# A change to a kernel

A Trainium2 kernel in raw Bass. Each change is traced through the code before it is run; then its result is given, and at the end why.

## The inputs

From the reference program:

~~~python
D_MODEL = 1024
BATCH = 1
SEQ = 256
DEPTH = 2
GRID_W = 64
ROPE_THETA = 10000.0
Q_BLOCK = 128
EPS = 1e-6
PLE_DIM = 256
MLA_HEADS = 8
MLA_Q_LORA = 256
MLA_KV_LORA = 128
MLA_NOPE = 64
MLA_ROPE = 32
MLA_V = 64
GLA_HEADS = 4
GLA_DK = 64
GLA_DV = 128
GLA_GATE_RANK = 16
GLA_GATE_NORM = 16.0
GLA_CHUNK = 64
GQA_HEADS = 16
GQA_KV_HEADS = 4
GQA_HEAD_DIM = 64
N_EXPERTS = 16
EC_CAPACITY_FACTOR = 2
EXPERT_FF = 1024
D_MIX = MLA_HEADS * MLA_V + GLA_HEADS * GLA_DV
EVEN_SPLITS = (MLA_Q_LORA, MLA_KV_LORA, MLA_ROPE,
               GLA_HEADS * GLA_DK, GLA_HEADS * GLA_DK, GLA_HEADS * GLA_DV,
               2 * GLA_GATE_RANK, GLA_HEADS * GLA_DV)
ODD_SPLITS = (GQA_HEADS * GQA_HEAD_DIM, GQA_KV_HEADS * GQA_HEAD_DIM, GQA_KV_HEADS * GQA_HEAD_DIM)
N_EVEN = (DEPTH + 1) // 2
N_ODD = DEPTH // 2
DEEPNORM_ALPHA = (2.0 * DEPTH) ** 0.25
DEEPNORM_BETA = (8.0 * DEPTH) ** -0.25
HEAD_DIM = 64
RET_HEADS = (3 * D_MODEL // 8) // HEAD_DIM
RET_CHUNK = 256
MOBA_TOPK = 3
def setup_inputs(seed=0):
    out = dict(first_inputs(seed))
    for name, value in second_inputs(seed + 1).items():
        if name != "x":
            out[name + "_2"] = value
    return out
def setup_inputs(seed=0):
    import zlib
    import numpy as np
    out = dict(_drawn_inputs(seed))
    spreads = {}
    factors = {'mla_q_norm': 8.0,
     'mla_kv_norm': 8.0,
     'gla_gate_w_fwd': 3.378,
     'gla_gate_b_fwd': 6.922,
     'gla_gate_w_bwd': 3.218,
     'gla_gate_b_bwd': 6.989,
     'gla_norm': 8.0,
     'gqa_q_norm': 8.0,
     'gqa_k_norm': 8.0,
     'ple_gate_b': 8.0,
     'ffn1_norm_2': 3.975,
     'conv_b_2': 2.946,
     'conv_ln_g_2': 28.35,
     'conv_ln_b_2': 26.001,
     'ffn2_norm_2': 5.069,
     'final_norm_2': 7.46,
     'mix_norm_2': 3.729}
    for name, (base, spread) in spreads.items():
        noise = np.random.default_rng([zlib.crc32(name.encode()), seed]).standard_normal(out[name].shape)
        drawn = base * np.exp(spread * noise) if base else spread * noise
        out[name] = __import__('jax').numpy.asarray(drawn.astype(out[name].dtype))
    for name, factor in factors.items():
        out[name] = (out[name] * factor).astype(out[name].dtype)
    return out
~~~

## The kernel

This version passes the check below. Parts that the changes do not touch are left out, as marked.

~~~python
import concourse.bass as bass
import concourse.mybir as mybir
import numpy as np
from concourse.alu_op_type import AluOpType as ALU
F32 = mybir.dt.float32
BF16 = mybir.dt.bfloat16
I32 = mybir.dt.int32
F32R = mybir.dt.float32r
ACT = mybir.ActivationFunctionType
AX = mybir.AxisListType.X
P = 128
SEQ = 256
TILES = SEQ // P
D = 1024
DC = D // P
DEPTH = 2
EPS = 1e-6
ALPHA = (2.0 * DEPTH) ** 0.25
BANK = 512
# ... lines 20 to 22 left out
GLA_HEADS, DK, DV, RANK, CHUNK = 4, 64, 128, 16, 64
# ... lines 24 to 40 left out
EXPERTS, FF, PLE_DIM = 16, 1024, 256
CAP = 2 * SEQ // EXPERTS
GATE_HALVES = 2
# ... lines 44 to 59 left out
    row = np.repeat(np.arange(SEQ // 64, dtype=np.float32), 64)
# ... lines 61 to 88 left out
class Signal:
    def __init__(self, nc, name):
        self.sem = nc.alloc_semaphore(name)
        self.base = 0
    def at(self, n):
        return self.base + n
    def advance(self, n):
        self.base += n
class Chain:
    def __init__(self, nc, name):
        self.sem = nc.alloc_semaphore(name)
        self.steps = 0
    def link(self, engine, instruction):
        self.steps += 1
        instruction.then_inc(self.sem, 1)
        engine.wait_ge(self.sem, self.steps)
class WeightStream:
# ... lines 106 to 113 left out
    def add(self, loads, index, n_loads=1):
# ... lines 115 to 123 left out
    def load(self, sp, u, index):
# ... lines 125 to 136 left out
def plan_weights(nc, stream, t):
# ... lines 138 to 174 left out
    def ffn(which, layer):
        wg, wu, wd = (t[f"ffn{which}_{k}_2"] for k in ("wg", "wu", "wd"))
        def up(slot, f0):
            halves = slot.rearrange("p (h c f) -> p h c f", h=2, c=DC)
            return [(halves[:, h], w[layer, :, bass.ds(f0, FG)].rearrange("(c p) f -> p c f", p=P))
                    for h, w in enumerate((wg, wu))]
        def down(slot, f0):
            return [(slot[:, 0:2 * D].rearrange("p (c n) -> p c n", c=2),
                     wd[layer, bass.ds(f0, FG), :].rearrange("(c p) n -> p c n", p=P))]
        for i in range(F_GROUPS):
            stream.add(up, i * FG, 2)
            stream.add(down, i * FG)
    for layer in range(DEPTH):
# ... lines 188 to 197 left out
    for layer in range(DEPTH):
# ... lines 199 to 204 left out
def build_program(nc, t, out):
# ... lines 206 to 215 left out
    ln_params = sb("ln_params", 2, D)
    ident = sb("ident", P)
# ... lines 218 to 223 left out
    zeros_bf = sb("zeros_bf", BANK, dtype=BF16)
    half_power = sb("half_power", 32)
# ... lines 226 to 235 left out
    x_hi, x_lo = x_both[:, 0, :, :], x_both[:, 1, :, :]
# ... lines 237 to 240 left out
    PLE_IN_AT, NORM_ROWS_AT, REST_AT, LOOP_AT, ONE_HOT_AT, RANKS_AT, ROUTER_AT, SQUARES_AT = (
# ... lines 242 to 253 left out
    ps = nc.alloc_psum_tensor("psum", [P, 8, BANK], F32)
# ... lines 255 to 259 left out
    dve_chain, act_chain, pool_chain = (Chain(nc, n) for n in ("dve_chain", "act_chain", "pool_chain"))
# ... lines 261 to 267 left out
        def __init__(self, at=0):
# ... lines 269 to 289 left out
    def setup(block):
        @block.sync
        def _(sp):
            sp.dma_start(ident[:, :], t["c_ident"]).then_inc(setup_loaded.sem, 16)
            sp.dma_start(x[:, :, :], t["x"][0].rearrange("(a p) d -> p a d", p=P)).then_inc(setup_loaded.sem, 16)
        @block.gpsimd
        def _(pool):
            pool.memset(zeros_bf[:, :], 0.0).then_inc(zeros_made.sem, 1)
            pool_chain.link(pool, pool.memset(half_power[:, :], -0.5))
    def load_routers(sp):
        for layer in range(DEPTH):
# ... lines 301 to 307 left out
            sp.dma_start(dst, src, allow_slow_non_contiguous=True).then_inc(odd_loaded.sem, 16)
    def odd_constants_ready(engine):
        engine.wait_ge(odd_loaded.sem, 64)
    zeros_made = signal("zeros_made")
    SPARE_BANK = 7
    def idle_products(pe, n):
        for _ in range(n):
            pe.matmul(ps[:, SPARE_BANK, :], zeros_bf[:, 0:P], zeros_bf[:, :], start=True, stop=True)
    columns_made, gains_loaded = signal("columns_made"), signal("gains_loaded")
    x_written = signal("x_tiles_written")
    def column_steps(src, high, low, gain=None, rows_ready=None, idle=(0, 0, 0), before_turns=None,
                     spare_bank_free=None, banks=(0, 1, 2, 3)):
        turned, kept = signal("columns_turned"), signal("columns_high_kept")
        def place(c, a):
            bank, at = (c // 2, c % 2) if gain is None else (2 * (c // 4) + c % 2, c // 2 % 2)
            return ps[:, banks[bank], at * SEQ + a * P:at * SEQ + (a + 1) * P]
        def chunk(c):
            return ps[:, banks[2 * (c // 4) + c % 2], c // 2 % 2 * SEQ:(c // 2 % 2 + 1) * SEQ]
        def turn(pe):
            if rows_ready is None:
                pe.wait_ge(zeros_made.sem, 1)
            if before_turns is not None:
                before_turns(pe)
            idle_products(pe, idle[0])
            setup_ready(pe)
            if gain is not None:
                order = list(x_order)
                for a, h in order:
                    if (a, h) == (1, 0):
                        idle_products(pe, idle[1])
                    half_ready(pe, a, h)
                    for c in (4 * h, 4 * h + 2, 4 * h + 1, 4 * h + 3):
                        last = pe.transpose(place(c, a), src[:, a, c * P:(c + 1) * P], ident[:, :])
                        if c // 2 % 2 and a == TILES - 1:
                            last.then_inc(turned.sem, 1)
                return
            for a in range(TILES):
                if a == TILES - 1 and idle[1]:
                    if spare_bank_free is not None:
                        spare_bank_free(pe)
                    idle_products(pe, idle[1])
                if rows_ready is not None:
                    rows_ready(pe, a)
                for c in range(DC):
                    last = pe.transpose(place(c, a), src[:, a, c * P:(c + 1) * P], ident[:, :])
                    if c % 2 and a == TILES - 1:
                        last.then_inc(turned.sem, 1)
            idle_products(pe, idle[2])
        def keep_high(act, wanted=range(DC)):
            if gain is None:
                for b in range(DC // 2):
                    act.wait_ge(turned.sem, turned.at(b + 1))
                    act.copy(high[:, 2 * b:2 * b + 2, :],
                             ps[:, banks[b], :].rearrange("p (c q) -> p c q", c=2)).then_inc(kept.sem, 2)
# ... lines 362 to 368 left out
        def keep_low(dve, wanted=range(DC)):
            if gain is None:
                for b in range(DC // 2):
                    dve.wait_ge(kept.sem, kept.at(2 * b + 2))
                    both = slice(2 * b, 2 * b + 2)
                    dve.tensor_tensor(low[:, both, :], ps[:, banks[b], :].rearrange("p (c q) -> p c q", c=2),
                                      high[:, both, :].bitcast(F32), ALU.subtract).then_inc(columns_made.sem, 2)
                return
            for c in wanted:
                dve.wait_ge(kept.sem, kept.at(c + 1))
                dve.scalar_tensor_tensor(out=low[:, c, :], in0=chunk(c), scalar=gain[:, c:c + 1],
                                         in1=high[:, c, :].bitcast(F32), op0=ALU.mult,
                                         op1=ALU.subtract).then_inc(columns_made.sem, 1)
        return turn, keep_high, keep_low
    by_chunks_made = [False]
    def close_columns(by_chunks=False):
        signal("columns_turned").advance(DC // 2), signal("columns_high_kept").advance(DC)
        columns_made.advance(DC)
        by_chunks_made[0] = by_chunks
    def columns_ready(engine, c=DC - 1):
        if by_chunks_made[0] or c % 2 == 0 or c == DC - 1:
            made = c + 1 if by_chunks_made[0] else c // 2 * 2 + 2
            engine.wait_ge(columns_made.sem, columns_made.at(made - DC))
    def to_columns(block, src, high, low, first_high, load, first_low=None, rows_ready=None, cast_first=False,
                   idle=(0, 0, 0), before_turns=None, spare_bank_free=None):
        turn, keep_high, keep_low = column_steps(src, high, low, rows_ready=rows_ready, idle=idle,
                                                 before_turns=before_turns, spare_bank_free=spare_bank_free)
        @block.sync
        def _(sp):
            load(sp)
        @block.tensor
        def _(pe):
            turn(pe)
        @block.scalar
        def _(act):
            if cast_first:
                first_high(act)
            keep_high(act)
            if not cast_first:
                first_high(act)
        @block.vector
        def _(dve):
            if first_low is not None:
                first_low(dve)
            keep_low(dve)
        close_columns()
    class PartedProducts:
        def __init__(self, first, n, x_high, x_low, banks, parts=w_parts, freed=None,
                     x_made=None, tile_done=None, columns=None, after=None, halves_first=False):
# ... lines 418 to 427 left out
        def at(self, s, n):
            earlier = 0 if self.after is None or self.after.closed else self.after.units
            return s.at((1 if s is self.low else 2) * earlier + n)
# ... lines 431 to 443 left out
        def part_low(self, dve, i, half):
            k, src = self.order.index((i, half)), self.raw(i, half)
            dve.wait_ge(self.high.sem, self.at(self.high, k + 1))
            dve.tensor_tensor(self.w_lo[:, k % 2, 0:src.shape[-1]], src, self.w_hi[:, k % 2, 0:src.shape[-1]].bitcast(F32),
                              ALU.subtract).then_inc(self.low.sem if half == 0 else stream.used, 1)
        def first_high(self, act):
            self.part_high(act, 0, 0), self.part_high(act, 0, 1)
        def products(self, pe, i, only=None, between=None):
            width = self.width(i)
            for half in (range(2) if only is None else (only,)):
# ... lines 454 to 456 left out
                for w_part, x_parts in ((high, (self.x_high, self.x_low)), (low, (self.x_high,))):
                    if w_part is high:
                        pe.wait_ge(self.high.sem, self.at(self.high, place + 1))
                        if i == 0 and self.x_made is not None:
                            pe.wait_ge(self.x_made.sem, self.x_made.at(half + 1))
# ... lines 462 to 465 left out
                    for a in range(TILES):
                        k = TILES * i + a
                        bank = self.banks[k % len(self.banks)]
# ... lines 469 to 490 left out
    def projection(n, banks=(4, 5, 6, 7, 0, 1, 2, 3)):
        return PartedProducts(stream.taken, n, x_hi, x_lo, banks, freed=signal("projection_kept"))
    def project(block, job, dst, leading=0, extra=None, activated=None, more_loads=None):
        n, units, banks, freed = job.n, job.units, job.banks, job.freed
        stream.take(units)
        extra, activated = extra or {}, activated or {}
        nothing = lambda engine, k: None
# ... lines 498 to 508 left out
        def _(act):
            def keep(i):
                job.wait(act, i)
                n0 = i * BANK - leading if i * BANK >= leading else n - leading + i * BANK
                for a in range(TILES):
                    bank = ps[:, banks[(TILES * i + a) % len(banks)], 0:job.width(i)]
# ... lines 515 to 539 left out
    def inverse_root(pool, dst, sums, count):
        n = dst.shape[-1]
        pool_chain.link(pool, pool.tensor_scalar(dst, sums, 1.0 / count, EPS, ALU.mult, ALU.add))
        return pool.tensor_tensor(dst, dst, half_power[:, 0:n], ALU.pow)
    def rotate(engine, first, second, cos, sin, scratch, chain=dve_chain):
# ... lines 545 to 548 left out
        chain.link(engine, engine.tensor_tensor(sc, second, cos, ALU.mult))
        engine.tensor_tensor(first, fc, ss, ALU.subtract)
# ... lines 551 to 574 stand in the diff
        x_order[:] = order
        x_written.advance(2 * TILES)
    def half_ready(engine, a, h):
        engine.wait_ge(x_written.sem, x_written.at(x_order.index((a, h)) + 1 - 2 * TILES))
    def tile_ready(engine, a):
        half_ready(engine, a, 1)
    def part_mix(dve, half):
        chunks = slice(half * DC // 2, (half + 1) * DC // 2)
        dve_chain.link(dve, dve.tensor_copy(x_hi[:, chunks, :], mix_cols[:, chunks, :]))
        dve.tensor_tensor(mix_lo[:, chunks, :], mix_cols[:, chunks, :], x_hi[:, chunks, :].bitcast(F32),
                          ALU.subtract).then_inc(signal("mix_parts_made").sem, 1)
    def mix_products(job, first_parted=False):
# ... lines 587 to 597 left out
    def mix_out_norm(block, layer, attended=None, begun=None):
        wanted, got, first_tile = (signal(s) for s in ("root_wanted", "root_ready", "first_tile_summed"))
        job = begun or PartedProducts(stream.take(2), D, x_hi, mix_lo, range(4), x_made=signal("mix_parts_made"),
                                      tile_done=first_tile)
# ... lines 602 to 604 left out
        stats = stat[:, 0:32].rearrange("p (a k) -> p a k", a=TILES)
        @block.sync
        def _(sp):
            sp.wait_ge(job.x_made.sem, job.x_made.at(2))
# ... lines 609 to 634 left out
        def _(dve):
# ... lines 636 to 643 left out
            for h in range(2):
                cols = slice(h * BANK, (h + 1) * BANK)
                for a in range(TILES):
                    if (h, a) == (1, 0):
                        dve.wait_ge(first_tile.sem, first_tile.at(1))
                    else:
                        job.wait(dve, h)
# ... lines 651 to 664 stand in the diff
                  first_bank=0, turned_deep=2):
        deep = 4
        pairs = heads // 2
        nothing = lambda engine, step: None
# ... lines 669 to 678 left out
        def bank(h):
# ... lines 680 to 818 left out
    def even_mixer(block):
# ... lines 820 to 842 left out
        job = PartedProducts(first, EVEN_IN, x_hi, x_lo, (0, 1, 2, 3), freed=signal("projection_kept"), columns=EVEN_UNITS)
# ... lines 844 to 902 left out
        to_columns(block, x, x_hi, x_lo, job.first_high, load, idle=(10, 0, 12))
# ... lines 904 to 1185 left out
        for par, bank in ((1, 0), (0, 4)):
# ... lines 1187 to 1318 left out
        def _(act):
            def keep(i):
                job.wait(act, i)
                n0, w = EVEN_UNITS[i]
                for a in range(TILES):
                    bank = ps[:, (TILES * i + a) % 4, 0:w]
# ... lines 1325 to 1468 left out
    def odd_mixer(block):
# ... lines 1470 to 1482 left out
        job = projection(ODD_IN)
        kept = job.freed
        K0, V0 = GQA_HEADS * HD, (GQA_HEADS + KV_HEADS) * HD
        def load(sp):
            tile_ready(sp, 1)
            load_params(sp, (ln_params[:, 0, :], spread(t["ln1_g"][1])), (ln_params[:, 1, :], spread(t["ln1_b"][1])),
                        (causal, t["c_causal"]), (group_mean, t["c_group_mean"]))
        to_columns(block, x, x_hi, x_lo, lambda act: None, load, rows_ready=tile_ready, idle=(34, 6, 0))
        tables_gained, squared, summed, rooted, doubled, rotated, turned, placed = (signal(s) for s in (
            "rope_tables_gained", "squares_made", "squares_summed", "root_ready", "k_heads_doubled",
            "q_heads_rotated", "columns_turned", "q_columns_kept"))
        starts = [K0, 0, half_heads * HD]
# ... lines 1495 to 1506 left out
        def sum_heads(dve, g):
            n = TILES * count[g]
            dve.wait_ge(squared.sem, squared.at(g + 1))
            dve.tensor_reduce(stat_of(g, 0), squares[:, 0:n * HD].rearrange("p (h d) -> p h d", d=HD), AX,
                              ALU.add).then_inc(summed.sem, 1)
        def root_heads(pool, g):
            pool.wait_ge(summed.sem, summed.at(g + 1))
            root, n = stat_of(g, 64), TILES * count[g]
            a, b = (1.0 / HD, EPS) if g == 0 else (1.0, HD * EPS)
            pool_chain.link(pool, pool.tensor_scalar(root, stat_of(g, 0), a, b, ALU.mult, ALU.add))
            pool.tensor_tensor(root, root, half_power[:, 0:n], ALU.pow).then_inc(rooted.sem, 1)
# ... lines 1518 to 1542 left out
        def finish_keys(dve):
            dve_chain.link(dve, rotate_heads(dve, 0))
            dve.wait_ge(rooted.sem, rooted.at(1))
            root = stat_of(0, 64).rearrange("p (a h u) -> p a h u", a=TILES, u=1)
# ... lines 1547 to 1600 left out
        project(block, job, h, leading=2 * KV_HEADS * HD,
                extra={"tensor": heads_on_tensor, "scalar": heads_on_scalar, "vector": heads_on_vector, "gpsimd": heads_on_gpsimd})
# ... lines 1603 to 1678 left out
    def experts(block, layer, next_high, next_low=None):
# ... lines 1680 to 1688 left out
        rest = mem.take(TILES, D)
# ... lines 1690 to 1735 left out
        def keep_ple(act, i):
# ... lines 1737 to 1741 left out
            act.copy(rest[:, a, h * BANK:(h + 1) * BANK], ps[:, ple_banks[i], :]).then_inc(ple_vk.sem, 1)
# ... lines 1743 to 1745 left out
        def low_row(dve, a, half):
# ... lines 1747 to 1749 left out
            dve.tensor_tensor(by_chunks(rows_lo[:, a, :])[:, chunks], in_chunks(x[:, a, :])[:, :, chunks].rearrange("p q c -> p c q"),
                              by_chunks(rows_hi[:, a, :].bitcast(F32))[:, chunks], ALU.subtract).then_inc(rows_low.sem, 1)
# ... lines 1752 to 1759 left out
        def load(sp):
# ... lines 1761 to 1765 left out
        to_columns(block, x, gate_hi, gate_lo, before_columns, load,
                   rows_ready=tile_ready, cast_first=True, idle=(0, 6, 0), before_turns=ple_products,
                   spare_bank_free=lambda pe: pe.wait_ge(ple_vk.sem, ple_vk.at(1)))
# ... lines 1769 to 1782 left out
        biased, gated, ple_added = signal("ple_gates_biased"), signal("ple_gates_activated"), signal("ple_values_gated")
# ... lines 1784 to 1821 left out
        def down(pe, slot_unit, arrival, at, zeros=0):
# ... lines 1823 to 1842 left out
        def scatter(pe, at, back=back_now, partial=partial):
            pe.wait_ge(back_set.sem, at(back_set, 1))
            for h, part in enumerate((part_0, part_1)):
                pe.wait_ge(part.sem, at(part, 1))
                for a in range(TILES):
                    last = pe.matmul(ps[:, 2 * h + a, :], back[:, a * P:(a + 1) * P],
                                     partial[:, h * BANK:(h + 1) * BANK], start=False, stop=False,
                                     skip_group_check=True)
                last.then_inc(scattered.sem, 1)
        column_turned, column_high = signal("columns_turned"), signal("columns_high_kept")
        def column_bank(b):
# ... lines 1854 to 1868 left out
        def keep_low_columns(dve):
            for b in range(DC // 2):
                both = slice(2 * b, 2 * b + 2)
                dve.wait_ge(column_high.sem, column_high.at(2 * b + 2))
                dve.tensor_tensor(gate_lo[:, both, :], column_bank(b), gate_hi[:, both, :].bitcast(F32),
                                  ALU.subtract).then_inc(columns_made.sem, 2)
# ... lines 1875 to 1891 left out
        def activate(act, at, slot_unit, count, aside=False):
# ... lines 1893 to 1900 left out
        def keep_first(act, slot_unit, count, partial=partial):
            act.wait_ge(used, count(slot_unit + 6))
            act.copy(partial[:, 0:BANK], ps[:, 6, :]).then_inc(part_0.sem, 1)
# ... lines 1904 to 1910 left out
        def part_quarter_low(dve, h, q):
# ... lines 1912 to 1914 left out
            dve.tensor_tensor(low, quarter_raw(h, q), high.bitcast(F32),
                              ALU.subtract).then_inc(quarter_low.sem if q < QUARTERS - 1 else used, 1)
        def activate_gates(act, h):
            for a in range(TILES):
                act.wait_ge(biased.sem, biased.at(TILES * h + a + 1))
                act.activation(ps[:, 6 + a, :], ps[:, 6 + a, :], ACT.Sigmoid).then_inc(gated.sem, 1)
        def gate_values(dve, h):
            cols = slice(h * BANK, (h + 1) * BANK)
            dve.wait_ge(quarter_read.sem, quarter_read.at(QUARTERS * (h + 1)))
            for a in range(TILES):
                dve.tensor_tensor(ps[:, 6 + a, :], ps[:, 6 + a, :], bias[:, cols], ALU.add).then_inc(biased.sem, 1)
            for a in range(TILES):
# ... lines 1927 to 1937 stand in the diff
            dve.tensor_tensor(hidden, silu_g, ps[:, 5, 0:QW], ALU.mult).then_inc(hid.sem, 1)
        def keep_second(dve, slot_unit, count, partial=partial):
            dve.wait_ge(used, count(slot_unit + 6))
            dve.tensor_copy(partial[:, BANK:], ps[:, 7, :]).then_inc(part_1.sem, 1)
        def at_early(n):
            return lambda s, i: s.at(n + i)
        def at_looped(e, expert):
            return lambda s, i: e + s.at(expert + i)
# ... lines 1946 to 1949 left out
        def gather_first(pe):
            for part in (rows_hi, rows_lo):
                for a in range(TILES):
                    for c in range(DC):
                        if part is rows_lo and c % (DC // 2) == 0:
                            pe.wait_ge(rows_low.sem, rows_low.at(2 * a + c // (DC // 2) + 1))
                        last = pe.matmul(ps[:, FIRST_BANK, c * FIRST * CAP:(c + 1) * FIRST * CAP],
                                         part[:, a, c * P:(c + 1) * P], one_hot[:, a, 0:FIRST * CAP],
                                         start=part is rows_hi and a == 0 and c == 0,
                                         stop=part is rows_lo and a == TILES - 1, skip_group_check=True)
            last.then_inc(gathered.sem, 1)
        def gather(pe, chunks):
            pe.wait_ge(hot.sem, hot.at(2))
            for c in chunks:
                if c >= 4:
                    pe.wait_ge(kept.sem, kept.at(c - 3))
                for a in range(TILES):
                    for part in (rows_hi, rows_lo):
                        last = pe.matmul(ps[:, c % 4, :], part[:, a, c * P:(c + 1) * P], one_hot[:, a, :],
# ... lines 1969 to 1974 stand in the diff
                act.copy(picked_cols[:, c], ps[:, c % 4, :].rearrange("p (e s) -> p e s", e=EXPERTS)
                         ).then_inc(kept.sem, 1)
        def turn_first(pe):
            pe.wait_ge(four.sem, four.at(TILES))
            for i in range(FIRST):
                for a in range(TILES):
                    last = pe.transpose(ps[:, TURN_BANK, i * SEQ + a * P:i * SEQ + (a + 1) * P],
                                        first_four[:, i, a].rearrange("p j s -> p (j s)"), ident[:, :])
# ... lines 1983 to 2018 left out
        def _(sp):
# ... lines 2020 to 2040 left out
            for row, name in enumerate(("ln2_g", "ln2_b")):
                sp.dma_start(ln_params[:, row, :], spread(t[name][layer])).then_inc(norm_rows.sem, 16)
            stream.issue(sp)
        @block.tensor
        def _(pe):
# ... lines 2046 to 2089 left out
            for b in range(4):
                pe.matmul(ps[:, b, :], zeros_bf[:, 0:P], zeros_bf[:, :], start=True, stop=False,
                          skip_group_check=True)
# ... lines 2093 to 2105 stand in the diff
                    turn_columns(pe)
                if n < GATE_HALVES:
# ... lines 2108 to 2142 left out
        def _(dve):
# ... lines 2144 to 2151 left out
            dve.tensor_tensor(aff, lg, wide(top), ALU.subtract).then_inc(maxed.sem, 1)
# ... lines 2153 to 2165 left out
            dve.tensor_tensor_scan(rank[0:EXPERTS, :], ones[0:EXPERTS, :],
                                   chosen[0:EXPERTS, :], 0.0, ALU.mult, ALU.add).then_inc(ranked.sem, 1)
# ... lines 2168 to 2200 left out
        def _(pool):
            pool.memset(ones, 1.0).then_inc(ones_made.sem, 1)
            pool.wait_ge(router_high.sem, router_high.at(1))
            pool.tensor_tensor(router_lo[:, :, :], router, router_hi[:, :, :].bitcast(F32),
                               ALU.subtract).then_inc(router_low_kept.sem, 1)
# ... lines 2206 to 2220 left out
        for s in (logits, affs, turned, exped, logit_rows, logit_kept, router_high,
                  router_low_kept, maxed, ones_made):
            s.advance(1)
        ranked.advance(2), turned_back.advance(2)
        rows_high.advance(TILES), rows_low.advance(2 * TILES), hot.advance(2), four.advance(2 * TILES)
        ple_v.advance(3), ple_vk.advance(4)
        gathered.advance(DC + 1), kept.advance(DC), spread_s.advance(EXPERTS // 2), spread_kept.advance(EXPERTS // 2 - 1)
        norm_rows.advance(32), aside_used.advance(ASIDE)
        for s, parts in zip(aside_arrived, aside_places):
            s.advance(16 * len(parts))
# ... lines 2231 to 2237 stand in the diff
        wanted, got = signal("root_wanted"), signal("root_ready")
        stats = stat[:, 0:32].rearrange("p (a k) -> p a k", a=TILES)
        @block.vector
        def _(dve):
            dve.wait_ge(norm_rows.sem, norm_rows.at(0))
# ... lines 2243 to 2255 stand in the diff
        def _(act):
# ... lines 2257 to 2264 stand in the diff
    square_sums = stat[:, 112:112 + TILES].rearrange("p (a u) -> p a u", u=1)
    squared = signal("tiles_squared")
    def square_half(act, a, h, at=SQUARES_AT):
        half_ready(act, a, h)
        act.activation(Arena(at + a * D + h * BANK).take(BANK), x[:, a, h * BANK:(h + 1) * BANK], ACT.Square,
                       accum_out=half_sums[:, a, h:h + 1]).then_inc(squared.sem, 1)
    def tile_roots(pool):
        pool.wait_ge(squared.sem, squared.at(2 * TILES))
        pool_chain.link(pool, pool.tensor_tensor(square_sums, half_sums[:, :, 0:1], half_sums[:, :, 1:2], ALU.add))
        return inverse_root(pool, square_roots, square_sums.rearrange("p a u -> p (a u)"), D)
    def rms_columns(block, next_gains, banks, squares_at=SQUARES_AT, idle=(0, 0, 0), between_high=None,
                    between_low=None, more_params=()):
        rooted = signal("root_ready")
        turn, keep_high, keep_low = column_steps(x, x_hi, x_lo, gain=norm_cols, rows_ready=tile_ready, idle=idle,
                                                 banks=banks)
        @block.sync
        def _(sp):
            stream.issue(sp)
            if more_params:
                tile_ready(sp, 1)
                load_params(sp, *more_params)
        @block.tensor
        def _(pe):
            turn(pe)
        @block.scalar
        def _(act):
            order = list(x_order)
            if between_high is None:
                square_half(act, *order[0], squares_at), square_half(act, *order[1], squares_at)
                keep_high(act)
                square_half(act, *order[2], squares_at), square_half(act, *order[3], squares_at)
            else:
                keep_high(act)
                between_high(act)
                for a, h in order:
                    square_half(act, a, h, squares_at)
        @block.vector
        def _(dve):
            if between_low is None:
                keep_low(dve)
            else:
                keep_low(dve, range(DC // 2))
                between_low(dve)
                keep_low(dve, range(DC // 2, DC))
        @block.gpsimd
        def _(pool):
            tile_roots(pool).then_inc(rooted.sem, 1)
            pool.wait_ge(rooted.sem, rooted.at(1))
            pool.tensor_scalar(half_roots, square_roots, 0.5, None, ALU.mult).then_inc(rooted.sem, 1)
        rooted.advance(2), squared.advance(2 * TILES), gains_loaded.advance(16)
        close_columns(by_chunks=True)
        @block.sync
        def _(sp):
            if next_gains is not None:
                columns_ready(sp)
                load_gains(sp, next_gains)
# ... lines 2321 to 2325 left out
    def first_ffn_low(dve, after=0):
        high = signal("up_high_kept")
        dve.wait_ge(high.sem, high.at(after + 1))
        dve.tensor_tensor(up_lo[:, 0], ffn_up_weights(stream.taken)[:, :, :, 0:P], up_hi[:, 0].bitcast(F32),
                          ALU.subtract).then_inc(signal("up_low_kept").sem, 1)
    def ffn(block, next_gains, banks, next_high=None, next_low=None, idle=(0, 0, 0),
            squares_at=SQUARES_AT):
        mem = Arena(13312)
        silu_g = mem.take(2, SEQ)
        hidden = mem.take(2, SEQ)
        root_row = Arena(arena_size - SEQ).take(SEQ)
        steps_total = 2 * F_GROUPS
# ... lines 2338 to 2344 left out
        first_tile = signal("first_tile_summed")
# ... lines 2346 to 2353 left out
            return stream.slot(first + k // 2 * 2 + 1)[:, k % 2 * D:(k % 2 + 1) * D]
        def arrived(engine, u, r):
            value = stream.value[u]
            step = stream.value[u + WEIGHT_SLOTS] - value if u + WEIGHT_SLOTS < first + 2 * F_GROUPS else 0
            engine.wait_ge(stream.arrived[u % WEIGHT_SLOTS], shifted(r, step, value))
        rms_columns(block, next_gains, banks, squares_at, idle)
        stream.take(2 * F_GROUPS)
        assert stream.issued == first + WEIGHT_SLOTS
        def all_steps(engine, step, last, before_loop=None, between=None):
            step(0, 0)
            if between is not None:
# ... lines 2365 to 2386 left out
        def _(pe):
# ... lines 2388 to 2393 left out
            def clear_sums():
                pe.wait_ge(row_turned.sem, row_turned.at(2))
                for b in range(4):
                    pe.matmul(ps[:, b, :], zeros_bf[:, 0:P], zeros_bf[:, :], start=True, stop=False,
                              skip_group_check=True)
            def down(k, r):
# ... lines 2400 to 2405 left out
                for a, h in TILES_FIRST:
                    for x_part, w_part in ((hid_hi, down_hi), (hid_hi, down_lo), (hid_lo, down_hi)):
                        last = pe.matmul(ps[:, 2 * h + a, :], x_part[:, f, a * P:(a + 1) * P],
                                         w_part[:, f, h * BANK:(h + 1) * BANK], start=False, stop=False,
                                         skip_group_check=True)
                    if k == steps_total - 1 and (a, h) != (1, 1):
                        last.then_inc(first_tile.sem, 1)
# ... lines 2413 to 2473 left out
        def _(dve):
# ... lines 2475 to 2518 left out
            for k, (a, h) in enumerate(TILES_FIRST):
# ... lines 2520 to 2523 left out
                cols = slice(h * BANK, (h + 1) * BANK)
# ... lines 2525 to 2532 left out
    MIXER_BANKS = (2, 3) + ((0, 1, 2, 3) * len(MIX_UNITS))[0:TILES * (len(MIX_UNITS) - 1)]
# ... lines 2534 to 2536 left out
    def first_mixer_high(act):
        mixer_products().part_high(act, 0, 0)
    def second_mixer(block, layer):
# ... lines 2540 to 2562 left out
        gated, conv_turned, conv_kept, padded, tapped = (signal(s) for s in (
# ... lines 2564 to 2577 left out
        job = mixer_products()
        rms_columns(block, t["ffn2_norm_2"][layer], (4, 5, 6, 7), IN_2, between_high=lambda act: job.part_high(act, 0, 1),
                    between_low=lambda dve: job.part_low(dve, 0, 0), more_params=[
# ... lines 2581 to 2900 left out
        def _(act):
            def keep(i):
# ... lines 2903 to 2907 left out
                for a in range(TILES):
                    bank, root = ps[:, MIXER_BANKS[TILES * i + a], 0:w], square_roots[:, a:a + 1]
# ... lines 2910 to 3023 left out
    def mix_out(block, job):
        first_tile = signal("first_tile_summed")
# ... lines 3026 to 3033 left out
        def _(dve):
            part_mix(dve, 1)
            job.part_low(dve, 0, 1), job.part_low(dve, 1, 1)
            for h in range(2):
                if h == 1:
                    first_ffn_low(dve)
                for a in range(TILES):
                    if (h, a) == (1, 0):
                        dve.wait_ge(first_tile.sem, first_tile.at(1))
                    else:
                        job.wait(dve, h)
                    cols = slice(h * BANK, (h + 1) * BANK)
                    dve.tensor_tensor(x[:, a, cols], x[:, a, cols], ps[:, job.banks[2 * h + a], :],
                                      ALU.add).then_inc(x_written.sem, 1)
        job.close()
        job.x_made.advance(2), x_closed(HALVES_FIRST), first_tile.advance(1)
    def final_norm(block):
# ... lines 3051 to 3068 left out
        def _(dve):
            params_ready(dve)
            dve.wait_ge(rooted.sem, rooted.at(1))
            for a in range(TILES):
                dve.scalar_tensor_tensor(out=normed[:, a, :], in0=x[:, a, :], scalar=roots[:, a:a + 1],
                                         in1=ln_params[:, 0, :], op0=ALU.mult, op1=ALU.mult).then_inc(done.sem, 1)
# ... lines 3075 to 3078 left out
    with nc.Block() as block:
        out_job = even_mixer(block)
        mix_out_norm(block, 0, begun=out_job)
# ... lines 3082 to 3085 left out
        for layer in range(DEPTH):
            more = layer + 1 < DEPTH
            if layer:
                ffn(block, t["mix_norm_2"][layer], (6, 7, 0, 2), next_high=first_mixer_high)
            else:
                ffn(block, t["mix_norm_2"][layer], (0, 1, 2, 3), next_high=first_mixer_high, idle=(34, 6, 0))
            mix_out(block, second_mixer(block, layer))
            ffn(block, t["ffn1_norm_2"][layer + 1] if more else None, (2, 3, 6, 7),
                next_high=first_ffn_high if more else None, next_low=first_ffn_low if more else None, squares_at=MIX_LO_AT + DC * SEQ)
        final_norm(block)
INPUTS = ["x", "p", "w_in_even", "mla_q_norm", "w_uq", "mla_kv_norm", "w_ukv", "gla_gate_w_fwd", "gla_gate_b_fwd",
          "gla_gate_w_bwd", "gla_gate_b_bwd", "gla_norm", "w_in_odd", "gqa_q_norm", "gqa_k_norm", "w_o", "ln1_g",
          "ln1_b", "router_w", "w1", "w3", "w2", "ple_gate_w", "ple_gate_b", "ple_w", "ln2_g", "ln2_b",
          "positions_2", "ffn1_norm_2", "ffn1_wg_2", "ffn1_wu_2", "ffn1_wd_2", "mix_norm_2", "w_in_2", "conv_w_2",
# ... lines 3100 to 3113 left out
~~~

## The check

Each version is built for the chip and then run in the instruction-level simulator with its race detector on. The run must end, and the outputs must be finite and agree with the reference within bounds. A version can fail by a data race, a semaphore race, a deadlock, NaN or inf, wrong values, a read of memory that it has not written, or a refusal by the build. The simulator fills memory that was never written with NaN and refuses most reads of bytes that still belong to an earlier tile.

## Change 1, to the kernel above

~~~diff
--- before.py
+++ after.py
@@ -551,24 +551,25 @@
         return engine.tensor_tensor(second, fs, sc, ALU.add)
     def norm_stats(dve, y, stats, h, a):
         return dve.bn_stats(stats[:, a, 6 * h:6 * h + 6], y[:, a, h * BANK:(h + 1) * BANK])
-    def layer_norm_steps(dve, y, stats, wanted, got):
+    def layer_norm_tile(dve, stats, a, last, wanted):
+        dve_chain.link(dve, last)
+        dve.bn_aggr(stats[:, a, 12:14], stats[:, a, 0:12]).then_inc(wanted.sem, 1)
+    def layer_norm_steps(dve, source, y, stats, wanted, got):
+        by_halves = lambda row: row.rearrange("p (h d) -> p h d", h=2)
         for a in range(TILES):
-            last = dve.bn_aggr(stats[:, a, 12:14], stats[:, a, 0:12])
-        last.then_inc(wanted.sem, 1)
-        dve.wait_ge(wanted.sem, wanted.at(1))
-        for a in range(TILES):
-            dve_chain.link(dve, dve.scalar_tensor_tensor(out=y[:, a, :], in0=y[:, a, :], scalar=stats[:, a, 12:13],
-                                                         in1=ln_params[:, 0, :], op0=ALU.subtract, op1=ALU.mult))
-            if a == 0:
-                dve.wait_ge(got.sem, got.at(1))
+            dve.wait_ge(wanted.sem, wanted.at(a + 1))
+            dve_chain.link(dve, dve.scalar_tensor_tensor(out=by_halves(y[:, a, :]), in0=source(a),
+                                                         scalar=stats[:, a, 12:13], in1=by_halves(ln_params[:, 0, :]),
+                                                         op0=ALU.subtract, op1=ALU.mult))
+            dve.wait_ge(got.sem, got.at(a + 1))
             dve.scalar_tensor_tensor(out=x[:, a, :], in0=y[:, a, :], scalar=stats[:, a, 14:15],
                                      in1=ln_params[:, 1, :], op0=ALU.mult, op1=ALU.add).then_inc(x_written.sem, 2)
-    def layer_norm_root(pool, stats, wanted, got):
-        pool.wait_ge(wanted.sem, wanted.at(1))
-        root = stats[:, :, 14:15]
-        pool_chain.link(pool, pool.tensor_scalar(root, stats[:, :, 13:14], 1.0, EPS, ALU.mult, ALU.add))
-        pool.tensor_tensor(root, root, half_power[:, 0:TILES].rearrange("p (a u) -> p a u", u=1),
-                           ALU.pow).then_inc(got.sem, 1)
+    def layer_norm_roots(pool, stats, wanted, got):
+        for a in range(TILES):
+            pool.wait_ge(wanted.sem, wanted.at(a + 1))
+            root = stats[:, a, 14:15]
+            pool_chain.link(pool, pool.tensor_scalar(root, stats[:, a, 13:14], 1.0, EPS, ALU.mult, ALU.add))
+            pool.tensor_tensor(root, root, half_power[:, 0:1], ALU.pow).then_inc(got.sem, 1)
     TILES_FIRST, HALVES_FIRST = [(0, 0), (0, 1), (1, 0), (1, 1)], [(0, 0), (1, 0), (0, 1), (1, 1)]
     x_order = list(TILES_FIRST)
     def x_closed(order):
@@ -651,14 +652,15 @@
                     dve_chain.link(dve, dve.scalar_tensor_tensor(out=y[:, a, cols], in0=x[:, a, cols], scalar=ALPHA,
                                                                  in1=ps[:, job.banks[2 * h + a], :], op0=ALU.mult, op1=ALU.add))
                     last = norm_stats(dve, y, stats, h, a)
-            dve_chain.link(dve, last)
-            layer_norm_steps(dve, y, stats, wanted, got)
+                    if h == 1:
+                        layer_norm_tile(dve, stats, a, last, wanted)
+            layer_norm_steps(dve, lambda a: y[:, a, :].rearrange("p (h d) -> p h d", h=2), y, stats, wanted, got)
         @block.gpsimd
         def _(pool):
-            layer_norm_root(pool, stats, wanted, got)
+            layer_norm_roots(pool, stats, wanted, got)
         job.close()
         for s in (job.x_made, wanted, got, first_tile):
-            s.advance(2 if s is job.x_made else 1)
+            s.advance(1 if s is first_tile else 2)
         x_closed(TILES_FIRST)
         ple_turned.advance(1), ple_kept.advance(1)
     def attention(block, heads, q_of, k_of, v_of, mix_head, scale, masked, mem, beside=None, row_scale=None,
@@ -1927,11 +1929,11 @@
                 dve.wait_ge(gated.sem, gated.at(TILES * h + a + 1))
                 last = dve.tensor_tensor(rest[:, a, cols], rest[:, a, cols], ps[:, 6 + a, :], ALU.mult)
             last.then_inc(ple_added.sem, 1)
-            dve.wait_ge(ple_added.sem, ple_added.at(h + 1))
+            dve.wait_ge(ple_added.sem, ple_added.at(2 * h + 1))
             for a in range(TILES):
                 last = dve.scalar_tensor_tensor(out=rest[:, a, cols], in0=x[:, a, cols], scalar=ALPHA,
                                                 in1=rest[:, a, cols], op0=ALU.mult, op1=ALU.add)
-            dve_chain.link(dve, last)
+            last.then_inc(ple_added.sem, 1)
         def hide(dve, at, slot_unit, count):
             dve.wait_ge(silued.sem, at(silued, 1))
             dve.wait_ge(used, count(slot_unit + 4))
@@ -1969,6 +1971,12 @@
                                          start=a == 0 and part is rows_hi,
                                          stop=a == TILES - 1 and part is rows_lo)
                 last.then_inc(gathered.sem, 1)
+        def add_rest(pe):
+            pe.wait_ge(ple_added.sem, ple_added.at(2 * GATE_HALVES))
+            for h in range(2):
+                for a in range(TILES):
+                    pe.matmul(ps[:, 2 * h + a, :], ident[:, :], rest[:, a, h * BANK:(h + 1) * BANK], start=False,
+                              stop=False, skip_group_check=True)
         def keep_gathered(act, chunks):
             for c in chunks:
                 act.wait_ge(gathered.sem, gathered.at(c + 2))
@@ -2093,13 +2101,15 @@
             scatter(pe, at[0], first_back[:, 0])
             scatter(pe, at[1], first_back[:, 1], second_partial)
             for n, (expert, count, unit) in enumerate(loops):
+                if expert == EXPERTS - 1:
+                    add_rest(pe)
                 with pe.Fori(0, count) as e:
                     at = at_looped(e, expert)
                     tokens_for(pe, at)
                     zeros = 9 if expert == EXPERTS - 1 else 0
                     more_zeros(pe, zeros)
                     up(pe, unit, arrived_in_loop(e), zeros=zeros)
-                    pe.wait_ge(ple_added.sem, ple_added.at(min(n, GATE_HALVES)))
+                    pe.wait_ge(ple_added.sem, ple_added.at(2 * min(n, GATE_HALVES)))
                     down(pe, unit, arrived_in_loop(e), at, zeros)
                     scatter(pe, at)
                 if n == 0:
@@ -2231,7 +2241,7 @@
         close_columns()
         quarter_high.advance(QUARTERS * GATE_HALVES), quarter_read.advance(QUARTERS * GATE_HALVES)
         quarter_low.advance((QUARTERS - 1) * GATE_HALVES)
-        biased.advance(TILES * GATE_HALVES), gated.advance(TILES * GATE_HALVES), ple_added.advance(GATE_HALVES)
+        biased.advance(TILES * GATE_HALVES), gated.advance(TILES * GATE_HALVES), ple_added.advance(2 * GATE_HALVES)
         for s in (token_set, back_set, silued, hid, h_turned, h_kept, part_0, part_1):
             s.advance(EXPERTS)
         scattered.advance(2 * EXPERTS)
@@ -2243,13 +2253,10 @@
             for h in range(2):
                 dve.wait_ge(scattered.sem, scattered.at(h + 1 - 2))
                 for a in range(TILES):
-                    cols = slice(h * BANK, (h + 1) * BANK)
-                    last = dve.tensor_tensor(rest[:, a, cols], rest[:, a, cols], ps[:, 2 * h + a, :], ALU.add)
-                dve_chain.link(dve, last)
-                for a in range(TILES):
-                    last = norm_stats(dve, rest, stats, h, a)
-            dve_chain.link(dve, last)
-            layer_norm_steps(dve, rest, stats, wanted, got)
+                    last = dve.bn_stats(stats[:, a, 6 * h:6 * h + 6], ps[:, 2 * h + a, :])
+                    if h == 1:
+                        layer_norm_tile(dve, stats, a, last, wanted)
+            layer_norm_steps(dve, lambda a: ps[:, a:a + 3:2, :], rest, stats, wanted, got)
             if next_low is not None:
                 next_low(dve)
         @block.scalar
@@ -2257,8 +2264,8 @@
             next_high(act)
         @block.gpsimd
         def _(pool):
-            layer_norm_root(pool, stats, wanted, got)
-        wanted.advance(1), got.advance(1)
+            layer_norm_roots(pool, stats, wanted, got)
+        wanted.advance(2), got.advance(2)
         x_closed(TILES_FIRST)
     square_roots, half_roots = (stat[:, at:at + TILES] for at in (114, 116))
     half_sums = stat[:, 118:118 + 2 * TILES].rearrange("p (a h) -> p a h", a=TILES)
~~~

### Trace

1. The hunks, in order.
- `layer_norm_tile` is new: link `last`, then `bn_aggr` of tile a, which raises `wanted` by 1 per tile.
- `layer_norm_steps` gains `source`. The first op reads `source(a)` as [P, 2, 512] and waits `wanted` at a+1; the second waits `got` at a+1. `layer_norm_roots` works per tile on `stats[:, a, 13:15]`.
- `mix_out_norm`: `bn_aggr` moves into h == 1, the source is `y` in SBUF, and `wanted` and `got` advance by 2.
- `gate_values`: `ple_added` rises twice per half. The wait goes to 2h+1, and the closing `dve_chain.link` becomes an increment.
- `add_rest`: four matmuls of `ident` with `rest` into banks 0 to 3.
- The PE loop calls `add_rest` before the loop of expert 15, and its wait becomes `2 * min(n, GATE_HALVES)`.
- `ple_added.advance(2 * GATE_HALVES)`.
- Closing norm of `experts`: `bn_stats` reads PSUM directly, and `layer_norm_steps` gets `ps[:, a:a + 3:2, :]`. The adds into `rest` are gone. `wanted` and `got` advance by 2.

2. Root handshake. For a=0, `bn_aggr` raises `wanted` to 1, the pool computes the root in column 14 and raises `got` to 1. For a=1 both go to 2. DVE waits `wanted` 1 before reading the mean at column 12, and `got` 1 before reading column 14; then 2 and 2. The pool's second op follows a link. The totals of 2 and 2 equal the new advances, and `first_tile` still advances by 1. The old wait on `wanted` guarded the mean and the new one does so per tile.

3. Statistics inputs. In `mix_out_norm`, each y write is linked before its `bn_stats`, and `layer_norm_tile` links the h=1 `bn_stats` of its tile, later on the same queue than the h=0 one. The aggregate therefore reads finished stats. In `experts`, the `bn_stats` inputs are guarded by `scattered.at(h + 1 - 2)`, and the same link precedes `bn_aggr`.

4. `ple_added` by hand. In half 0 the mult pair gives 1, DVE waits 1, and the scaled-add pair gives 2. Half 1 gives 3, a wait on 3, then 4. PE waits 0 in loop n=0, 2 in n=1, and 4 from n=2. The total of 4 equals the advance. All increments come from DVE, in order. Could the removed link have protected a DVE reader of `rest`? The next half uses other columns, and the final norm no longer reads `rest` before writing it, so the printed lines show no such reader.

5. `add_rest` timing. It waits for 4 before the loop of expert 15. Could that deadlock? The loop already waited for both halves before `down`, and the gate work for n < 2 sits between loops on PE. The placement of `gate_values` among the DVE loops is in left-out lines, so the printed lines show no cycle here.

6. `add_rest` values. The bank is 2h+a, the same map as `scatter`. With `ident` stationary, the product is `rest` itself. The banks were opened by `start=True` zero products, and `start=False` then accumulates, since the Trainium skill's PSUM page says that a matmul without `first_mm` adds where the bit is set. Free size is 512 fp32, one bank. The last expert's `scatter` follows on PE, and matmuls complete in program order, so the final `scattered` also covers these four. DVE overwrites `rest` only after that.

7. Legality of the new norm op. `ps[:, a:a + 3:2, :]` gives banks 0 and 2 for a=0, and banks 1 and 3 for a=1. Output and `ln_params` are viewed as [P, 2, 512]. Only one tensor input is in PSUM. The Trainium skill's errata notes say that one instruction may read several PSUM banks. Halves h=0 and h=1 of tile a are exactly those banks.

8. Lifetime of banks 0 to 3. The old code read every bank in the adds into `rest`, all before any write of `x`. Now the DVE order is:
- a=0: read banks 0 and 2, link, wait `got` 1, write `x[:, 0, :]`, `x_written` += 2;
- a=1: wait `wanted` 2, read banks 1 and 3, link, wait `got` 2, write `x[:, 1, :]`, `x_written` += 2.

Who writes banks 1 and 3 next, and what does that writer wait for?

9. The odd mixer calls `to_columns(block, x, x_hi, x_lo, ..., rows_ready=tile_ready, idle=(34, 6, 0))`, with default banks (0, 1, 2, 3). In `turn`, PE runs 34 idle products on bank 7. Then, for a=0, it calls `rows_ready(pe, 0)`, which is `half_ready(engine, 0, 1)`: index 1 in TILES_FIRST, hence `at(2 - 4)`, two increments above the value before the norm. Tile 0's write supplies exactly those two. PE then issues transposes into `ps[:, banks[c // 2], 0:128]`: c=0,1 in bank 0, c=2,3 in bank 1, c=4,5 in bank 2, c=6,7 in bank 3.

10. Does anything hold these until DVE has read banks 1 and 3 for tile 1? The same `nc.Block()` holds all stages, so no barrier shows. `before_turns` is None here, and `setup_ready` by its name concerns the initial loads. `wanted` and `got` are not waited on by PE. The wait on tile 1 comes only after all eight transposes of a=0. `idle` supplies time and no order, and it comes before the wait anyway. Lines 1470 to 1482 are left out; no printed line orders the pair.

11. The overlap follows directly. Once `x_written` reaches 2, DVE starts its 1024-element read of banks 1 and 3 while PE writes bank 1 after two transposes. Columns 0 to 127 are overwritten bytes too, so this is both a write after an unfinished read and an access of one bank by two engines. The PSUM page calls that a collision.

12. The later boundary repeats it: the first `ffn` with banks (0, 1, 2, 3) waits `half_ready(0, 0)` and writes banks 0 and 1. The call just before it is in left-out lines. In `mix_out_norm` the source is SBUF and all PSUM reads precede the x writes, so that place is clean.

13. Weighing: handshakes, counts, shapes and arithmetic close. The fault met first is at the end of the first `experts`, where tile 0's `x_written` releases PE into banks that DVE must still read for tile 1. It holds on any schedule because the order is absent. The forecast is a data race on PSUM banks 1 and 3.

Verdict before the run: it fails with a data race (chance of passing: 6 in 100).

### Result

The version failed with a data race.

~~~text
PsumBankConflict: PSUM bank conflict (core 0): PE WRITE(psum) and the earlier DVE READ(psum) both use PSUM bank 1, partitions 0-31, and nothing orders them: the earlier instruction is DVE instruction #246 and engine PE is only synchronized with DVE instructions through #245.
Prior Instruction I-3148 : DVE TensorScalarPtr wait:S[root_wanted]>=4 out=[dt.float32@arena_set+9216:[[18552, 128], [1, 1024]]] in=[dt.float32@psum_set+512:[[4096, 128], [1024, 2], [1, 512]], dt.float32@stat_set+28:[[128, 128], [1, 1]], dt.float32@ln_params_set:[[2048, 128], [1, 1024]]] op0=AluOpType.subtract reverse0=False op1=AluOpType.mult reverse1=False apply_transpose=False is_tensor_scalar_addr=False is_scalar_tensor_tensor=True is_tensor_tensor_scan=False negate_second_output=False  update:S[dve_chain]++1
Current Instruction I-3215 :  PE Matmult out=[dt.float32@psum_set+512:[[4096, 128], [1, 128]]] in=[dt.float32@ident_set:[[128, 128], [1, 128]], dt.float32@x_set+256:[[2048, 128], [1, 128]]] start_tensor_calc=True stop_tensor_calc=True is_transpose=True tile_size=(128, 128) tile_position=(0, 0) 
~~~

## Trying a fix

Steps 9 to 11 found this. I-3148 is tile 1's source read, starting at psum 512 and stepping 1024: banks 1 and 3. It is DVE #246, while PE knows only #245, the tile 0 write of `x`, before I-3215 transposes into bank 1.

~~~diff
--- before.py
+++ after.py
@@ -562,4 +562,5 @@
                                                          scalar=stats[:, a, 12:13], in1=by_halves(ln_params[:, 0, :]),
                                                          op0=ALU.subtract, op1=ALU.mult))
+        for a in range(TILES):
             dve.wait_ge(got.sem, got.at(a + 1))
             dve.scalar_tensor_tensor(out=x[:, a, :], in0=y[:, a, :], scalar=stats[:, a, 14:15],
~~~

Both source reads are now linked before either write of `x`, so the first `x_written` increment covers all four banks, for the odd mixer and for the later `ffn` alike. `wanted`, `got` and `x_written` keep their totals. The two `x` writes lose the link between them, but other DVE increments already follow one another that way. What remains is a fault in the second layer or in the values that this stop hid. Chance of passing: 86 in 100.

The patched version passed the check.

The run confirms that the message is gone and nothing follows it; the patched version was not run on a chip. The patch cures the fault: both linked source reads now precede the first `x_written` increment. It gives up the release of tile 0 ahead of tile 1's first norm op, the one that reads the source. In `mix_out_norm`, whose source is `y` in SBUF, that order is more than needed. The shared helper covers the later `ffn` too, though no run tested that site alone.

## Why change 1 failed

The rule is in the Trainium skill's PSUM page: accesses by two engines to one bank and quadrant need a semaphore between them, whatever bytes they touch. Before the change, the adds into `rest` had read all four banks, and the `dve_chain.link` after them came before any write of `x`, so every `x_written` increment also vouched for those reads. A chip could raise `PSUM_COLLISION` and read wrong data (not run).

The trace in hindsight. The cause was reached before the run: step 8 asked who writes banks 1 and 3 next, and steps 9 to 11 followed `rows_ready(pe, 0)` to bank 1. Step 9 gives the wrong columns for odd `c`: `place` puts those transposes of tile 0 in columns 256 to 383 of the bank, not 0 to 127. Its banks are right, so the conclusion stands. Steps 4, 5 and 10 lean on left-out lines; the result settles step 10 for this pair. Step 12's second site, the first `ffn` writing bank 1 after `half_ready(0, 0)`, is not named by the message. In the patched version the increment it waits for also comes after both source reads.

To carry over. When a change makes a consumer read PSUM directly instead of copying it out first, list which banks are still unread at each semaphore increment, and check which banks the engine released by that increment writes next.
